# A change to a kernel

A Trainium2 kernel in Tile. Each change is traced through the code before it is run; then its result is given, and at the end why.

## The inputs

From the reference program:

~~~python
D_MODEL = 1024
BATCH = 1
SEQ = 512
DEPTH = 1
N_ATTN_HEADS = 8
HEAD_DIM = 64
D_ATTN = N_ATTN_HEADS * HEAD_DIM
MOBA_BLOCK = 256
MOBA_TOPK = 3
MOBA_QUERY_CHUNK = 32
SSM_GROUP = 16
D_SSM = D_MODEL - D_ATTN
N_SSM_GROUPS = D_SSM // SSM_GROUP
SSM_STATE = 64
DT_MIN = 1e-3
DT_MAX = 1e-1
D_MIX = D_ATTN + D_SSM
D_IN = 3 * D_ATTN + D_SSM
D_FF = 256 * ((8 * D_MODEL // 3 + 255) // 256)
RMS_EPS = 1e-6
NEG_INF = -1e30
kernel_name = 'hymba_moba_s5_macaron_layer'
_first_inputs = setup_inputs
_narrow_inputs = setup_inputs
~~~

The reference program's inputs, by name, type and shape:

~~~text
x: float32 [1, 512, 1024]
ffn1_pre_g: float32 [1, 1024]
ffn1_w_gate: float32 [1, 1024, 2816]
ffn1_w_up: float32 [1, 1024, 2816]
ffn1_w_down: float32 [1, 2816, 1024]
ffn1_post_g: float32 [1, 1024]
mix_pre_g: float32 [1, 1024]
w_in: float32 [1, 1024, 2048]
lam_re: float32 [1, 32, 64]
lam_im: float32 [1, 32, 64]
log_dt: float32 [1, 32]
b_re: float32 [1, 32, 64, 16]
b_im: float32 [1, 32, 64, 16]
c_re: float32 [1, 32, 16, 64]
c_im: float32 [1, 32, 16, 64]
d_skip: float32 [1, 32, 16]
w_glu: float32 [1, 512, 512]
b_glu: float32 [1, 512]
attn_out_g: float32 [1, 512]
ssm_out_g: float32 [1, 512]
w_out: float32 [1, 1024, 1024]
mix_post_g: float32 [1, 1024]
ffn2_pre_g: float32 [1, 1024]
ffn2_w_gate: float32 [1, 1024, 2816]
ffn2_w_up: float32 [1, 1024, 2816]
ffn2_w_down: float32 [1, 2816, 1024]
ffn2_post_g: float32 [1, 1024]
~~~

## The kernel

This version passes the check below. Parts that the changes do not touch are left out, as marked.

~~~python
import math
from contextlib import ExitStack
import numpy as np
import concourse.bass as bass
import concourse.tile as tile
from concourse import mybir
F32 = mybir.dt.float32
F32R = mybir.dt.float32r
AF = mybir.ActivationFunctionType
OP = mybir.AluOpType
AX = mybir.AxisListType
PSUM = bass.MemoryType.PSUM
P = 128
S = 512
D = 1024
F = 2816
NF = F // P
NK = D // P
EPS = 1e-6
H = 256
class Core:
    def __init__(self, tc, ctx):
        self.tc = tc
        self.nc = nc = tc.nc
        self.ctx = ctx
        self.const = ctx.enter_context(tc.tile_pool(name="const", bufs=1))
        self.ps = ctx.enter_context(tc.tile_pool(name="ps", bufs=8, space=PSUM))
        self.wk = ctx.enter_context(tc.tile_pool(name="wk", bufs=1))
        self.wp = ctx.enter_context(tc.tile_pool(name="wp", bufs=4))
        self.ident = self.const.tile([P, P], F32, name="ident")
        self.h = [self.const.tile([P, D], F32, name=f"h{t}") for t in range(4)]
        self.xh = self.const.tile([P, NK, S], F32R, name="xh")
        self.xl = self.const.tile([P, NK, S], F32R, name="xl")
        self.mhalf = self.const.tile([P, 1], F32, name="mhalf")
        nc.vector.memset(self.mhalf, -0.5)
        self.n = 0
    def bank(self, name):
        self.n += 1
        return self.ps.tile([P, 512], F32, tag="ps", name=f"{name}_{self.n}")
    def small(self, name, w=1):
        self.n += 1
        return self.wk.tile([P, w], F32, tag=f"sm{w}", bufs=16 if w == 1 else 8, name=f"{name}_{self.n}")
    def rsqrt(self, ss, add):
        v, rs = self.small("v"), self.small("rs")
        if ss.shape[1] == 2:
            self.nc.vector.scalar_tensor_tensor(v, ss[:, 0:1], add, ss[:, 1:2], op0=OP.add, op1=OP.add)
        else:
            self.nc.vector.tensor_reduce(v, ss, AX.X, OP.add)
            self.nc.vector.tensor_scalar(v, v, add, None, op0=OP.add)
        self.nc.gpsimd.tensor_tensor(rs, v, self.mhalf, OP.pow)
        return rs
    def t512(self, name):
        self.n += 1
        return self.wk.tile([P, 512], F32, tag="t512", bufs=6, name=f"{name}_{self.n}")
    def gain(self, row, scale=None):
        nc = self.nc
        self.n += 1
        g = self.wk.tile([P, D], F32, tag="g", bufs=2, name=f"g_{self.n}")
        self.tc.keep_in_program_order(nc.sync.dma_start(g, row.partition_broadcast(P)))
        if scale is not None:
            nc.vector.tensor_scalar(g, g, scale, None, op0=OP.mult)
        return g
    def load(self, src, w=1024):
        self.n += 1
        raw = self.wp.tile([P, 1024], F32, tag="w0", bufs=3, name=f"w0_{self.n}")[:, :w]
        self.nc.sync.dma_start(raw, src)
        return raw
    def weight(self, src, w=1024, raw=None, pool=None, eng=None):
        nc = self.nc
        if raw is None:
            raw = self.load(src, w)
        self.n += 1
        hi, lo = ((pool or self.wp).tile([P, 1024], F32R, tag=f"w{i}", name=f"w{i}_{self.n}")[:, :w] for i in (1, 2))
        nc.scalar.activation(hi, raw, AF.Copy)
        (eng or nc.vector).tensor_tensor(lo, raw, hi.bitcast(F32), OP.subtract)
        return hi, lo
    def pre_norm(self, t, g, on_dve=False):
        nc = self.nc
        ss = self.small("ss", 2)
        xn = [self.t512("xn") for _ in range(2)]
        with self.tc.high_priority(PRIO):
            for q in range(2):
                src = self.h[t][:, 512 * q:512 * q + 512]
                if on_dve:
                    nc.vector.tensor_tensor_reduce(xn[q], src, src, 1.0, 0.0, OP.mult, OP.add, ss[:, q:q + 1])
                else:
                    nc.scalar.activation(xn[q], src, AF.Square, accum_out=ss[:, q:q + 1])
            rs = self.rsqrt(ss, D * EPS)
            for q in range(2):
                c = slice(512 * q, 512 * q + 512)
                nc.vector.scalar_tensor_tensor(xn[q], self.h[t][:, c], rs, g[q] if isinstance(g, list) else g[:, c],
                                               op0=OP.mult, op1=OP.mult)
        def transposes():
            with self.tc.high_priority(PRIO):
                for q in range(2):
                    self.turn(t, q, xn[q])
        return transposes
    def turn(self, t, q, xn):
        nc = self.nc
        pt = self.bank("tp")
        for j in range(4):
            nc.tensor.transpose(pt[:, j * P:(j + 1) * P], xn[:, j * P:(j + 1) * P], self.ident)
        p3 = pt.rearrange("p (k c) -> p k c", k=4)
        hi, lo = (x[:, 4 * q:4 * q + 4, t * P:(t + 1) * P] for x in (self.xh, self.xl))
        nc.scalar.activation(hi, p3, AF.Copy)
        nc.vector.tensor_tensor(lo, p3, hi.bitcast(F32), OP.subtract)
    def mm3(self, out, ah, al, bh, bl, first, last):
        nc = self.nc
        nc.tensor.matmul(out, ah, bh, start=first, stop=False)
        nc.tensor.matmul(out, ah, bl, start=False, stop=False)
        nc.tensor.matmul(out, al, bh, start=False, stop=last)
    def proj_T(self, units, out, cols, ks=range(NK)):
        hi, lo = units
        c0, c1 = cols
        for k in ks:
            self.mm3(out[:, c0:c1], hi[:, k * P:(k + 1) * P], lo[:, k * P:(k + 1) * P],
                     self.xh[:, k, c0:c1], self.xl[:, k, c0:c1], k == 0, k == NK - 1)
    def halves(self, units, hooks):
        for half in range(2):
            for i, (u, pb) in enumerate(units):
                self.proj_T(u, pb, (half * H, half * H + H))
                if half == 0:
                    for f in hooks.get(i, ()):
                        f()
    def open_ffn(self, ctx, tab):
        def pool(name, c, bufs=1):
            self.n += 1
            return c.enter_context(self.tc.tile_pool(name=f"{name}_{self.n}", bufs=bufs, reuse_waits="tile"))
        self.hid = pool("hida", ctx)
        below, low, self.top = ExitStack(), ExitStack(), ExitStack()
        self.xsum = pool("xsum", below)
        self.filler = None
        if tab is not None:
            self.filler = tab.steps(pool("tab", self.top), self.nc.vector)
        def drain():
            for _ in self.filler or ():
                pass
            self.filler = None
            self.top.close()
            self.top = ExitStack()
        def first():
            drain()
            self.late = pool("hidb", low).tile([P, NF - HALF_F, S], F32, name=f"late_{self.n}")
            self.sum = pool("sum", self.top)
        def second():
            drain()
            p = pool("split", self.top, 3)
            if tab is not None:
                self.filler = tab.rest(pool("rest", self.top), self.xsum, self.nc.vector)
            return p
        def third():
            drain()
            low.close()
            below.close()
            return pool("last", self.top, LAST)
        self.open_first, self.open_second, self.open_third = first, second, third
    def ring(self, tag, n, dt):
        base = 3 if tag == "w0" else 4
        i = self.turns[tag] = self.turns.get(tag, -1) + 1
        self.n += 1
        own = i % (base + n) < base
        return (self.wp if own else self.sum).tile([P, 1024], dt, tag=tag, bufs=base if own else n, name=f"{tag}_{self.n}")
    def parts(self, src):
        nc = self.nc
        hi, lo = self.ring("w1", 1, F32R), self.ring("w2", 1, F32R)
        nc.scalar.activation(hi, src, AF.Copy)
        nc.vector.tensor_tensor(lo, src, hi.bitcast(F32), OP.subtract)
        return hi, lo
    def input_sums(self):
        nc = self.nc
        v = nc.vector
        self.n += 1
        tt = [self.xsum.tile([P, 2, 4, H], F32R, tag=f"t{i}", name=f"t{i}_{self.n}") for i in (1, 2, 4)]
        tt = [(t[:, 0], t[:, 1]) for t in tt]
        def at(x, a, b, r):
            return x[:, 4 * a + 2 * r:4 * a + 2 * r + 2, H * b:H * b + H]
        def whole(a, b, r):
            f = self.t512("b").rearrange("p (k c) -> p k c", k=2)
            v.tensor_tensor(f, at(self.xh, a, b, r).bitcast(F32), at(self.xl, a, b, r).bitcast(F32), OP.add)
            return f
        def sub(f, g, hi, lo):
            v.tensor_tensor(f, f, g, OP.subtract)
            nc.scalar.activation(hi, f, AF.Copy)
            v.tensor_tensor(lo, f, hi.bitcast(F32), OP.subtract)
        for r in range(2):
            t1, t2, t4 = ([x[:, 2 * r:2 * r + 2] for x in t] for t in tt)
            b11, b12 = whole(0, 0, r), whole(0, 1, r)
            sub(b12, b11, *t1)
            b22 = whole(1, 1, r)
            sub(b22, b12, *t2)
            b21 = whole(1, 0, r)
            sub(b21, b22, *t4)
        def third():
            for r in range(2):
                b22, b12 = whole(1, 1, r), whole(0, 1, r)
                sub(b22, b12, at(self.xh, 0, 1, r), at(self.xl, 0, 1, r))
        x = (self.xh, self.xl)
        return third, {1: (*x, 0, 0), 2: (*x, 4, 0), 3: (*x, 4, H), 7: (*x, 0, H),
                       5: (*tt[0], 0, 0), 6: (*tt[1], 0, 0), 4: (*tt[2], 0, 0)}
    def weight_sums(self, raws, spare):
        nc = self.nc
        v = nc.vector
        p, r = slice(0, 512), slice(512, 1024)
        w = [{} for _ in raws]
        for d, (ra, rb) in zip(w, raws):
            a = self.parts(ra)
            d[1], d[2] = (*a, 0), (*a, 4)
        for d, (ra, rb), s1 in zip(w, raws, spare):
            self.n += 1
            x = [self.sum.tile([P, 512], F32R, tag=f"s1{j}", bufs=2, name=f"s1{j}_{self.n}") for j in "hl"]
            v.tensor_tensor(s1, rb[:, p], rb[:, r], OP.add)
            nc.scalar.activation(x[0], s1, AF.Copy)
            v.tensor_tensor(x[1], s1, x[0].bitcast(F32), OP.subtract)
            d[5] = (*x, 0)
        for d, (ra, rb), s1 in zip(w, raws, spare):
            v.tensor_tensor(rb[:, p], ra[:, p], rb[:, p], OP.subtract)
            v.tensor_tensor(ra[:, p], s1, ra[:, p], OP.subtract)
            v.tensor_tensor(ra[:, r], ra[:, r], ra[:, p], OP.subtract)
            c = self.parts(ra)
            d[6], d[3] = (*c, 0), (*c, 4)
        for d, (ra, rb) in zip(w, raws):
            b = self.parts(rb)
            d[7], d[4] = (*b, 0), (*b, 4)
        return w
    def pairs(self, wgu, f0, hidden, sums, done):
        nc = self.nc
        v = nc.vector
        self.turns = {}
        lo, hi = slice(0, H), slice(H, 512)
        banks = [[self.bank(n) for n in ("c11", "c21", "c12", "p5")] for m in range(2)]
        for m in range(2):
            for i in (1, 2):
                nc.tensor.matmul(banks[m][i][:, lo], self.xh[:, 0, :P], self.xh[:, 0, lo], start=True, stop=True)
        third, x = sums
        for fa in range(f0, NF, 2):
# ... lines 236 to 243 left out
            def product(m, i, out, first, last):
                ah, al, ka = w[m][i]
                bh, bl, kb, c = x[i]
                for k in range(4):
                    s = slice((ka + k) * P, (ka + k + 1) * P)
                    t = slice(c, c + H)
                    for n, (l, r) in enumerate(((ah, bh), (ah, bl), (al, bh))):
                        nc.tensor.matmul(out, l[:, s], r[:, kb + k, t], start=first and k == 0 and n == 0,
                                         stop=last and k == 3 and n == 2, skip_group_check=True)
            p5, c22 = [None, None], [None, None]
            for i in (1, 5, 6, 2, 7, 3, 4):
                for m in range(2):
                    c11, c21, c12, tmp = (b[:, lo] for b in banks[m])
                    product(m, i, {1: c11, 2: c11, 5: tmp, 3: c12}.get(i, c21), i in (1, 5), i in (5, 2, 3, 4))
                    with self.tc.high_priority(PRIO):
                        if i == 1:
                            nc.scalar.activation(c21, c11, AF.Copy)
                        elif i == 5:
                            p5[m] = self.t512("p5")[:, lo]
                            nc.scalar.activation(p5[m], tmp, AF.Copy)
                        elif i == 6:
                            v.tensor_tensor(c12, c21, p5[m], OP.add)
                        elif i == 7:
                            c22[m] = self.t512("c22")[:, lo]
                            v.tensor_tensor(c22[m], c21, p5[m], OP.add)
                if i in (2, 7, 3, 4):
                    f, h = {2: (0, 0), 7: (1, 1), 3: (0, 1), 4: (1, 0)}[i]
                    src = c22 if i == 7 else [banks[m][{2: 0, 3: 2, 4: 1}[i]][:, lo] for m in range(2)]
                    done(fa + f, h, *src)
    def ffn(self, wgu, wd, gains, tail, hooks, first, direct, store=None):
        nc = self.nc
        hidden, gpost, pools, sums = [], [], [], []
        def evac(f, pg, pu):
            sg = self.t512("sg")
            h = self.hid.tile([P, S], F32, name=f"h{f}_{self.n}", tag=f"h{f}")
            nc.scalar.activation(sg, pg, AF.Silu)
            nc.vector.tensor_tensor(h, sg, pu, OP.mult)
            hidden.append(h)
            if f == 3:
                gpost.extend(gains())
            for _ in range(STEPS.get(f, 0)):
                next(self.filler or iter(()), None)
            if f == max(1, direct - 3):
                sums.append(self.input_sums())
            if f == direct - 2:
                self.open_first()
        NS = 2
        us = [(u, self.bank("gu")) for u in first]
        self.halves(us, hooks)
        for f in range(NS):
            evac(f, us[2 * f][1], us[2 * f + 1][1])
        for f in range(NS, direct):
            ug, uu = self.weight(wgu[f, 0]), self.weight(wgu[f, 1])
            pg, pu = self.bank("pg"), self.bank("pu")
            self.proj_T(ug, pg, (0, S))
            self.proj_T(uu, pu, (0, S))
            evac(f, pg, pu)
        hidden.extend(self.hid.tile([P, S], F32, name=f"h{f}_{self.n}", tag=f"h{f}") for f in range(direct, HALF_F))
        hidden.extend(self.late[:, f] for f in range(NF - HALF_F))
        def done(f, half, pg, pu):
            sg = self.t512("sg")[:, :H]
            c = slice(half * H, half * H + H)
            nc.scalar.activation(sg, pg, AF.Silu)
            nc.vector.tensor_tensor(hidden[f][:, c], sg, pu, OP.mult)
        self.pairs(wgu, direct, hidden, sums[0], done)
        pools.append(self.open_second())
        def split(k, pool, bufs):
            hi, lo = (pool.tile([P, S], F32R, tag=f"s{j}", bufs=bufs, name=f"s{j}_{self.n}") for j in "hl")
            nc.scalar.activation(hi, hidden[k], AF.Copy)
            nc.vector.tensor_tensor(lo, hidden[k], hi.bitcast(F32), OP.subtract)
            return hi, lo
        def mm(t, d, k, a, w):
            c = slice(d * 512, (d + 1) * 512)
            self.mm3(acc[t][d], a[0][:, t * P:(t + 1) * P], a[1][:, t * P:(t + 1) * P], w[0][:, c], w[1][:, c],
                     k == order[0], k == order[-1])
        order = [*range(HALF_F, NF), *range(HALF_F)]
        acc = [[self.bank("d") for d in range(2)] for t in range(4)]
        held = []
        for i, k in enumerate(order):
            if i == NF - HALF_F:
                pools.append(self.open_third())
            last = i >= NF - LAST
            a = split(k, pools[-1], 3 if len(pools) == 1 else LAST + 2)
# ... lines 327 to 353 left out
        left = []
# ... lines 355 to 363 left out
LAST = 5
DIRECT1 = 8
STEPS = {1: 1, 2: 1, 3: 2, 4: 2, 5: 4}
DIRECT2 = 4
PRIO = 400
HALF_F = 11
def lay_gate_up(wg, wu):
    def one(w):
        return w.reshape(NK, P, NF, P).transpose(2, 1, 0, 3).reshape(NF, P, NK * P)
    return np.ascontiguousarray(np.stack([one(wg), one(wu)], axis=1))
DRAM = bass.MemoryType.DRAM
E32 = float(np.float32(math.e))
EDEL = math.log(math.e) - math.log(E32)
MAGIC = 12582912.0
# ... lines 378 to 380 left out
PIF = 3.1415925
def cmul(eng, ore, oim, ar, ai, br, bi, t1, t2):
    eng.tensor_tensor(t1, ar, br, OP.mult)
    eng.tensor_tensor(t2, ai, bi, OP.mult)
    eng.tensor_tensor(ore, t1, t2, OP.subtract)
    eng.tensor_tensor(t1, ar, bi, OP.mult)
    eng.tensor_tensor(t2, ai, br, OP.mult)
    eng.tensor_tensor(oim, t1, t2, OP.add)
class Tables:
    def __init__(self, core, ctx, lam, bpad, bturn, cpad, dcol, i32):
        self.core, self.nc = core, core.nc
        self.lam, self.bpad, self.bturn, self.cpad, self.dcol, self.i32 = lam, bpad, bturn, cpad, dcol, i32
        dp = ctx.enter_context(core.tc.tile_pool(name="tabdram", bufs=1, space=DRAM))
        self.si = [dp.tile([4, P, 512], F32, name=f"si{j}") for j in range(2)]
        self.ca = [dp.tile([4, P, 512], F32, name=f"ca{j}") for j in range(2)]
        self.e = [dp.tile([4, P, 512], F32, name=f"e{j}") for j in range(2)]
        self.m = dp.tile([4, P, 224], F32, name="m")
        self.w = dp.tile([2, 4, 16 * P], F32, name="win")
        self.sm = core.const.tile([P, 16, 24], F32, name="ssm_small")
        self.ns = 0
    def s16(self):
        self.ns += 1
        return self.sm[:, :, self.ns - 1]
    def powe(self, x):
        nc = self.nc
        y, c = self.s16(), self.tmp
        nc.gpsimd.tensor_tensor(y, self.ebase, x, OP.pow)
        nc.vector.tensor_scalar(c, x, EDEL, 1.0, op0=OP.mult, op1=OP.add)
        nc.vector.tensor_tensor(y, y, c, OP.mult)
        return y
    def scalars(self, pool):
        nc = self.nc
        v = nc.vector
        self.tmp, self.ebase = self.s16(), self.s16()
        v.memset(self.ebase, E32)
        pk = pool.tile([P, 48], F32, name="lam")
        self.core.tc.keep_in_program_order(nc.sync.dma_start(pk, self.lam))
        lr, li, ldt = pk[:, 0:16], pk[:, 16:32], pk[:, 32:48]
        dt = self.powe(ldt)
# ... lines 420 to 426 left out
        v.tensor_scalar(n, ang, 1.0 / (2 * math.pi), MAGIC, op0=OP.mult, op1=OP.add)
        v.tensor_scalar(n, n, MAGIC, None, op0=OP.subtract)
        for c in (C1, C2, C3):
            v.scalar_tensor_tensor(ang, n, -c, ang, op0=OP.mult, op1=OP.add)
        v.tensor_scalar(ang, ang, PIF, -PIF, op0=OP.min, op1=OP.max)
        si, co = self.s16(), self.s16()
        nc.scalar.activation(si, ang, AF.Sin)
        nc.scalar.activation(co, ang, AF.Sin, scale=0.5)
# ... lines 435 to 455 left out
        t2 = self.s16()
        cmul(v, u2r, u2i, co, si, co, si, t, t2)
        cmul(v, self.u4r, self.u4i, u2r, u2i, u2r, u2i, t, t2)
    def steps(self, pool, vec):
        nc, core = self.nc, self.core
        self.scalars(pool)
        def bc(a, *n):
            a = a.unsqueeze(2) if len(n) == 1 else a
            return a.to_broadcast([P, 16, n[0]])
        win = pool.tile([P, 2, 4, 16], F32, name="win")
        wt = [pool.tile([P, 16], F32, name=f"wt{j}") for j in range(2)]
# ... lines 467 to 471 left out
        ab = [pool.tile([P, 16, 32], F32, name=f"ab{j}") for j in range(2)]
        t1, t2 = (pool.tile([P, 512], F32, name=f"tt{j}").rearrange("p (c x) -> p c x", c=16) for j in range(2))
        b0 = [pool.tile([P, 16, 32], F32, name=f"b0{j}") for j in range(2)]
        for j in range(2):
            core.tc.keep_in_program_order(nc.sync.dma_start(b0[j].rearrange("p c x -> p (c x)"), self.bpad[j]))
        cx = [pool.tile([P, 16, 5, 32], F32, name=f"cx{j}") for j in range(2)]
# ... lines 478 to 492 left out
        dc = pool.tile([P, 4], F32, name="dcol")
        core.tc.keep_in_program_order(nc.sync.dma_start(dc, self.dcol))
        i32 = pool.tile([P, 32], F32, name="i32")
        core.tc.keep_in_program_order(nc.sync.dma_start(i32, self.i32))
        pt = core.bank("si")
# ... lines 498 to 501 left out
        for q in range(4):
            mst = pool.tile([P, 224], F32, name=f"mst{q}")
# ... lines 504 to 517 left out
    def rest(self, pool, wide, vec):
        nc, core = self.nc, self.core
        tt = wide.tile([P, 2, 512], F32, tag="t4", name="ett")
        tt = [tt[:, j] for j in range(2)]
        et = [wide.tile([P, 16, P], F32, tag=f"t{j + 1}", name=f"e{j}") for j in range(2)]
# ... lines 523 to 537 left out
        for q in range(4):
            f, b = ([pool.tile([P, 512], F32, tag=f"{n}{j}", name=f"{n}{j}_{q}") for j in range(2)] for n in "fb")
# ... lines 540 to 544 left out
            t = [pool.tile([P, 512], F32, tag=f"st{j}", name=f"st{j}_{q}") for j in range(2)]
# ... lines 546 to 550 left out
PRIO_A = 5000
ORDER = """k0a X0 q0 X1 k0b v0 Y0 v1 S0 X2 v2 v3 S1 T0 Y1 k1a X3 k1b q1 P0 T1 q2a S2 Y2 S3 q2b P1 T2 k2 P2
T3 Y3 S4 S5 q3a q3b k3a k3b T4 P3 G0 S6 T5 S7 P4 G1 A0 T6 P5 G2 A1 P6 T7 G3 P7 A3 A2"""
def mixer(core, tab, wq, wv, ws, woa, woz, wg, cols, rmat, gpost, tail, hooks, ahead):
    nc, tc = core.nc, core.tc
    ctxl, ctxa, ctxb = ExitStack(), ExitStack(), ExitStack()
    DP = ctxl.enter_context(tc.tile_pool(name="mixd", bufs=1, space=DRAM))
    L = ctxl.enter_context(tc.tile_pool(name="mixl", bufs=1, reuse_waits="tile"))
    A = ctxa.enter_context(tc.tile_pool(name="mixa", bufs=1, reuse_waits="tile"))
    v = nc.vector
    cc = L.tile([P, 12], F32, name="cols")
    nc.sync.dma_start(cc, cols)
    ga, gz, bg = cc[:, 0:4], cc[:, 4:8], cc[:, 8:12]
    hb = L.tile([P, 4], F32, name="hb")
    v.tensor_scalar(hb, bg, 0.5, None, op0=OP.mult)
    rm = A.tile([P, 512], F32, name="rm")
    nc.sync.dma_start(rm, rmat)
    ones = L.tile([P, 1], F32, name="ones")
    v.memset(ones, 1.0)
    mh4 = L.tile([P, 4], F32, name="mh4")
    v.memset(mh4, -0.5)
    qs = L.tile([P, 4], F32, name="qs")
# ... lines 573 to 575 left out
    sd = DP.tile([4, P, 4, P], F32, name="sd")
    yd = DP.tile([4, P, 4, P], F32, name="yd")
    u4 = [A.tile([P, 4, P], F32, name=f"u4_{q}") for q in range(4)]
    quad = lambda name: core.t512(name).rearrange("p (c j) -> p c j", c=4)
    us = [(core.weight(ws[q]), core.bank("s")) for q in range(4)]
    core.halves(us, hooks)
    for q, (u, pb) in enumerate(us):
        sp = quad("sperm")
# ... lines 584 to 588 left out
    kl = [A.tile([P, S], F32R, name=f"kl{e}") for e in range(2)]
    for e in range(2):
        v.memset(kl[e][64 - 64 * e:128 - 64 * e].bitcast(F32), 0.0)
    def project(j, m, part):
        if part != "b":
            qk[j] = core.weight(wq[j, m]), core.bank("qk")
        u, pb = qk[j]
        core.proj_T(u, pb, (0, S), {"a": range(4), "b": range(4, 8)}.get(part, range(8)))
        if part == "a":
            return
        with tc.high_priority(PRIO_A):
            stack(j, m, pb)
    def stack(j, m, pb):
        for e in range(2):
            own, other = slice(64 * e, 64 * e + 64), slice(64 - 64 * e, 128 - 64 * e)
            t = qk[j, e] = A.tile([P, S], F32R, tag=f"qk{j}{e}", name=f"qk{j}{m}{e}")
            if j == 0:
                g = qs[own, m:m + 1]
                nc.scalar.activation(t[own], pb[own], AF.Copy, scale=g)
                v.scalar_tensor_tensor(t[other], pb[own], g, t[own].bitcast(F32), op0=OP.mult, op1=OP.subtract)
            else:
                nc.scalar.activation(t[own], pb[own], AF.Copy)
                nc.scalar.activation(t[other], pb[own], AF.Copy)
                v.tensor_tensor(kl[e][own], pb[own], t[own].bitcast(F32), OP.subtract)
    vn = [A.tile([P, 8, P], F32R, name=f"vn{t}") for t in range(4)]
# ... lines 614 to 617 left out
        hi, lo = core.weight(wv[u])
# ... lines 619 to 629 left out
    at = [L.tile([P, S], F32, name=f"at{m}") for m in range(4)]
    asum = L.tile([P, S], F32, name="asum")
# ... lines 632 to 634 left out
    def scores(hd):
# ... lines 636 to 638 left out
        sp = sps[hd] = A.tile([P, 1280], F32, tag="sp", bufs=2, name=f"sp{hd}")
# ... lines 640 to 655 left out
    def transposed(hd):
        sp = sps[hd]
        hi, lo = pts[hd] = [A.tile([P, 1280], F32R, tag=f"pt{j}", name=f"pt{j}{hd}") for j in range(2)]
# ... lines 659 to 686 left out
    yt = [L.tile([P, 4, P], F32, name=f"yt{q}") for q in range(4)]
    st = {}
    def state(q):
        def ld(src, tag):
            t = A.tile([P, 4, P], F32, tag=tag, bufs=2 if tag[:2] == "si" else 1, name=f"{tag}{q}")
            nc.sync.dma_start(t.rearrange("p a b -> p (a b)"), src)
            return t
# ... lines 694 to 701 left out
        t1, t2, t3, t4 = (quad("rt") for i in range(4))
# ... lines 703 to 709 left out
        hr, hi = (A.tile([P, 4, P], F32, tag=f"h{i}", name=f"h{i}_{q}") for i in range(2))
# ... lines 711 to 721 left out
        tm = A.tile([P, 4, P], F32, tag="tm", name=f"tm{q}")
# ... lines 723 to 726 left out
    def read(q):
        ca, tm, hr, hi = st[q]
        py = core.bank("y").rearrange("p (c j) -> p c j", c=4)
# ... lines 730 to 737 left out
        nc.scalar.activation(w, w, AF.Tanh, scale=math.sqrt(2 / math.pi))
        y4 = quad("y4")
        v.scalar_tensor_tensor(y4, w, 1.0, py, op0=OP.add, op1=OP.mult)
        nc.sync.dma_start(yd[q], y4)
        for c in range(4):
            nc.sync.dma_start(yt[q][32 * c:32 * c + 32], yd[q].rearrange("(t r) c j -> c r t j", t=4)[c])
    def split(src, gain, k):
        hi, lo = core.xh[:, k], core.xl[:, k]
        nc.scalar.activation(hi, src, AF.Copy, scale=gain)
        v.scalar_tensor_tensor(lo, src, gain, hi.bitcast(F32), op0=OP.mult, op1=OP.subtract)
    wgs, pu = [], []
    def glu(m):
        if m == 0:
            wgs.extend(core.weight(wg[i]) for i in range(2))
            for q in range(4):
                src = yt[q].rearrange("p t j -> p (t j)")
                nc.scalar.activation(core.xh[:, 4 + q], src, AF.Copy)
                v.tensor_tensor(core.xl[:, 4 + q], src, core.xh.bitcast(F32)[:, 4 + q], OP.subtract)
        pu.append(core.bank("u"))
        for q in range(4):
            whi, wlo = wgs[q // 2]
            c = (q % 2) * 512 + m * P
            core.mm3(pu[m], whi[:, c:c + P], wlo[:, c:c + P], core.xh[:, 4 + q], core.xl[:, 4 + q], q == 0, q == 3)
    order = ORDER
    ops = dict(v=project_v, X=state, Y=read, S=scores, T=transposed, P=weigh, G=glu,
               A=lambda m: split(at[m], ga[:, m:m + 1], m))
    for o in order.split():
        with tc.high_priority(PRIO_A) if o[0] in "STP" else ExitStack():
# ... lines 766 to 772 left out
    def token_scale(sums, mul, add):
        pb = core.bank("ss")
        for t in range(4):
            nc.tensor.matmul(pb[:, t:t + 1], sums[:, t * P:(t + 1) * P], ones, start=True, stop=True)
        vv, rs = core.small("vv", 4), core.small("rs4", 4)
        v.tensor_scalar(vv, pb[:, :4], mul, add, op0=OP.mult, op1=OP.add)
        nc.gpsimd.tensor_tensor(rs, vv, mh4, OP.pow)
        return rs
    ctxa.close()
    B = ctxb.enter_context(tc.tile_pool(name="mixb", bufs=1, reuse_waits="tile"))
    zsum = B.tile([P, S], F32, name="zsum")
    for m in range(4):
        th = B.tile([P, 4, P], F32, tag="th", bufs=2, name=f"th{m}")
        nc.scalar.activation(th.rearrange("p t j -> p (t j)"), pu[m], AF.Tanh, bias=hb[:, m:m + 1], scale=0.25)
        zn = B.tile([P, S], F32, tag="zn", bufs=2, name=f"zn{m}")
# ... lines 788 to 795 left out
    mt = [B.tile([P, D], F32, name=f"mt{t}") for t in range(4)]
    zp = ctxb.enter_context(tc.tile_pool(name="wz", bufs=4, reuse_waits="tile"))
# ... lines 798 to 800 left out
        pb = [core.bank("wo") for d in range(2)]
# ... lines 802 to 816 left out
    def finish(t):
        with tc.high_priority(PRIO):
            ss = core.small("ssm", 2)
            for d in range(2):
                nc.scalar.activation(core.t512("junk"), mt[t][:, d * 512:(d + 1) * 512], AF.Square, accum_out=ss[:, d:d + 1])
            rs = core.rsqrt(ss, D * EPS)
            for d in range(2):
                c = slice(d * 512, (d + 1) * 512)
                v.tensor_tensor(mt[t][:, c], mt[t][:, c], gpost[:, c], OP.mult)
                v.scalar_tensor_tensor(core.h[t][:, c], mt[t][:, c], rs, core.h[t][:, c], op0=OP.mult, op1=OP.add)
        return tail(t)
# ... lines 828 to 832 left out
    left = [finish(0)]
    half_out(1, 1)
    left.append(finish(1))
    half_out(2, 1)
    left[0]()
    left.append(finish(2))
    half_out(3, 0)
    left[1]()
    ahead()
    half_out(3, 1)
    left.append(finish(3))
    ctxb.close()
    ctxl.close()
    return left[2:]
def lay_cols(w):
    k, m = w.shape
    return np.ascontiguousarray(w.reshape(k // P, P, m // P, P).transpose(2, 1, 0, 3).reshape(m // P, P, k))
def lay_rows(w, n):
    k, m = w.shape
    return np.ascontiguousarray(w.reshape(k // (P * n), n, P, m).transpose(0, 2, 1, 3).reshape(k // (P * n), P, n * m))
def lay_pair(x):
    return x.reshape(16, 2, 64).transpose(1, 2, 0).reshape(P, 16)
def lay_pad(x):
    y = np.zeros((2, 64, 16, 2, 16), x.dtype)
    z = x.reshape(16, 2, 64, 16)
    for g in range(2):
        y[g, :, :, g] = z[:, g].transpose(1, 0, 2)
    return y.reshape(P, 512)
def _lay(i):
    a = {k: np.asarray(v)[0] for k, v in i.items()}
    win, wo = a["w_in"], a["w_out"]
    out = dict(x=a["x"], ident=np.eye(P, dtype=np.float32))
    for f in (1, 2):
        n = f"ffn{f}_"
        out[f"wgu{f}"] = lay_gate_up(a[n + "w_gate"], a[n + "w_up"])
        out[f"wd{f}"] = a[n + "w_down"].reshape(NF, P, D)
    out["gains"] = np.stack([a[n] for n in ("ffn1_pre_g", "ffn1_post_g", "mix_pre_g", "mix_post_g", "ffn2_pre_g", "ffn2_post_g")])
    rel = np.arange(512)[None, :] - 384 - np.arange(P)[:, None]
    out["rmat"] = np.where(rel <= 0, rel, -1e30).astype(np.float32)
    out["i32"] = np.tile(np.eye(32, dtype=np.float32), (4, 1))
    out["lam"] = np.concatenate([lay_pair(a["lam_re"]), lay_pair(a["lam_im"]),
                                 lay_pair(np.repeat(a["log_dt"][:, None], 64, 1))], 1)
    out["bpad"] = np.stack([lay_pad(a["b_re"]), lay_pad(a["b_im"])])
    turn = out["bpad"].reshape(2, P, 16, 32).transpose(0, 3, 2, 1).reshape(2, 32, 16 * P)
    out["bturn"] = np.tile(turn, (1, 4, 1))
    out["cpad"] = np.stack([lay_pad(a["c_re"].transpose(0, 2, 1)), lay_pad(a["c_im"].transpose(0, 2, 1))])
    out["dcol"] = a["d_skip"].reshape(4, P).T
    out["cols"] = np.concatenate([a[n].reshape(4, P).T for n in ("attn_out_g", "ssm_out_g", "b_glu")], 1)
    out["wq"] = np.stack([lay_cols(win[:, :512]), lay_cols(win[:, 512:1024])])
    out["wv"] = lay_rows(win[:, 1024:1536], 2)
    out["ws"] = lay_cols(win[:, 1536:])
    for j, n in enumerate(("woa", "woz")):
        out[n] = np.stack([lay_rows(wo[512 * j:512 * j + 512, d * 512:d * 512 + 512], 2) for d in range(2)])
    out["wg"] = lay_rows(a["w_glu"], 2)
    return {k: np.ascontiguousarray(v) for k, v in out.items()}
WARM = (19, 3, 8, 3)
def layer(tc, ctx, a, out):
    nc = tc.nc
    c = Core(tc, ctx)
    sctx = ExitStack()
    sp = sctx.enter_context(tc.tile_pool(name="start", bufs=1))
    one = nc.const_aps.tensor(1.0, [P, 256], mybir.dt.bfloat16)
    row = sp.tile([1, D], F32, name="g0row")
    r32 = sp.tile([1, P], F32, name="r32")
    nc.vector.memset(r32, 32.0)
    gains = a["gains"]
    nc.sync.dma_start(c.h[0], a["x"][:P])
    nc.sync.dma_start(row, gains[0:1])
    nc.sync.dma_start(c.h[1], a["x"][P:2 * P])
    nc.sync.dma_start(c.ident, a["ident"])
    raws = [c.load(a["wgu1"][0, j]) for j in range(2)]
    for t in range(2, 4):
        nc.sync.dma_start(c.h[t], a["x"][t * P:(t + 1) * P])
    raws += [c.load(a["wgu1"][1, j]) for j in range(2)]
    tab = Tables(c, ctx, a["lam"], a["bpad"], a["bturn"], a["cpad"], a["dcol"], a["i32"])
    warm = c.bank("warm")
    def warm_up(n):
        for _ in range(n):
            nc.tensor.matmul(warm[:, :256], one[:, :P], one, start=True, stop=True)
    g = [c.bank("g0") for _ in range(2)]
    with tc.manual_schedule(engines={mybir.EngineType.DVE, mybir.EngineType.Activation}):
        warm_up(WARM[0])
        for q in range(2):
            nc.tensor.matmul(g[q], r32, row[:, 512 * q:512 * q + 512], start=True, stop=True)
        warm_up(WARM[1])
        ss, xn = [c.small("ss", 2) for t in range(2)], [[c.t512("xn") for q in range(2)] for t in range(2)]
        w0 = [c.wp.tile([P, 1024], F32R, tag=f"w{i}", name=f"first{i}") for i in (1, 2)]
        col = lambda q: slice(512 * q, 512 * q + 512)
        def square(t, q):
            src = c.h[t][:, col(q)]
            if t == 0 and q == 1:
                nc.vector.tensor_tensor_reduce(xn[t][q], src, src, 1.0, 0.0, OP.mult, OP.add, ss[t][:, q:q + 1])
            else:
                nc.scalar.activation(xn[t][q], src, AF.Square, accum_out=ss[t][:, q:q + 1])
        def scaled(t, q):
            nc.vector.scalar_tensor_tensor(xn[t][q], c.h[t][:, col(q)], rs[t], g[q], op0=OP.mult, op1=OP.mult)
        def split0(q):
            nc.scalar.activation(w0[0][:, col(q)], raws[0][:, col(q)], AF.Copy)
            nc.gpsimd.tensor_tensor(w0[1][:, col(q)], raws[0][:, col(q)], w0[0][:, col(q)].bitcast(F32), OP.subtract)
        square(0, 0)
        square(0, 1)
        rs = [c.rsqrt(ss[0], D * EPS)]
        square(1, 0)
        square(1, 1)
        scaled(0, 0)
        scaled(0, 1)
        rs.append(c.rsqrt(ss[1], D * EPS))
        c.turn(0, 0, xn[0][0])
        warm_up(WARM[3])
        split0(0)
        scaled(1, 0)
        scaled(1, 1)
        c.turn(0, 1, xn[0][1])
        split0(1)
        warm_up(WARM[2])
        c.turn(1, 0, xn[1][0])
        c.turn(1, 1, xn[1][1])
        first = [w0, c.weight(None, raw=raws[1])]
        left = [c.pre_norm(2, g)]
        first.append(c.weight(None, raw=raws[2]))
        left.append(c.pre_norm(3, g, on_dve=True))
        first.append(c.weight(None, raw=raws[3]))
    sctx.close()
    gn = []
    def load_gains():
        gn.append(c.gain(gains[2], 32.0))
        return [c.gain(gains[1])]
    with ExitStack() as s:
        c.open_ffn(s, tab)
        left = c.ffn(a["wgu1"], a["wd1"], load_gains, lambda t: c.pre_norm(t, gn[0]), {1: left[:1], 2: left[1:]},
                     first, DIRECT1)
    gp, gn = c.gain(gains[3], 32.0), c.gain(gains[4], 32.0)
    first = []
    left = mixer(c, tab, *(a[n] for n in ("wq", "wv", "ws", "woa", "woz", "wg", "cols", "rmat")), gp,
                 lambda t: c.pre_norm(t, gn), {0: left[:1], 2: left[1:]},
                 lambda: first.extend(c.weight(a["wgu2"][f, j]) for f in range(2) for j in range(2)))
    with ExitStack() as s:
        c.open_ffn(s, None)
        c.ffn(a["wgu2"], a["wd2"], lambda: [c.gain(gains[5])], None, {0: left[:1], 2: left[1:]}, first, DIRECT2, out)
def kernel(**inputs):
    import concourse.bacc as _bacc
    from concourse.bass_utils import run_bass_kernel_spmd as _run
    arrays = _lay(inputs)
    nc = _bacc.Bacc("TRN2", target_bir_lowering=False, num_devices=1, dynamic_dma_scratch_size=1024)
    aps = {n: nc.dram_tensor("in_" + n, x.shape, mybir.dt.from_np(x.dtype), kind="ExternalInput").ap()
           for n, x in arrays.items()}
    out = nc.dram_tensor("out_h", (S, D), F32, kind="ExternalOutput").ap()
    with tile.TileContext(nc, schedule_with_timeline_sim=True) as tc, tc.manual_schedule(engines={mybir.EngineType.PE, mybir.EngineType.Pool}), ExitStack() as ctx:
        layer(tc, ctx, aps, out)
    r = _run(nc, [{"in_" + n: x for n, x in arrays.items()}], core_ids=[0])
    return r.results[0]["out_h"].reshape(1, S, D)
~~~

## The check

Each version is built for the chip and then run in the instruction-level simulator with its race detector on. The run must end, and the outputs must be finite and agree with the reference within bounds. A version can fail by a data race, a semaphore race, a deadlock, NaN or inf, wrong values, a read of memory that it has not written, or a refusal by the build. The simulator fills memory that was never written with NaN and refuses most reads of bytes that still belong to an earlier tile. Tile gives a tile its slot at its first write; tiles of one tag take their slots in the order in which the code first writes them, while other ready work may be reordered; a deadlock over slots is found when the kernel is built.

## Change 1, to the kernel above

~~~diff
--- before.py
+++ after.py
@@ -34,12 +34,13 @@
         self.mhalf = self.const.tile([P, 1], F32, name="mhalf")
         nc.vector.memset(self.mhalf, -0.5)
         self.n = 0
+        self.xf = None
     def bank(self, name):
         self.n += 1
         return self.ps.tile([P, 512], F32, tag="ps", name=f"{name}_{self.n}")
     def small(self, name, w=1):
         self.n += 1
-        return self.wk.tile([P, w], F32, tag=f"sm{w}", bufs=16 if w == 1 else 8, name=f"{name}_{self.n}")
+        return self.wk.tile([P, w], F32, tag=f"sm{w}", bufs=12 if w == 1 else 8, name=f"{name}_{self.n}")
     def rsqrt(self, ss, add):
         v, rs = self.small("v"), self.small("rs")
         if ss.shape[1] == 2:
@@ -104,6 +105,65 @@
         hi, lo = (x[:, 4 * q:4 * q + 4, t * P:(t + 1) * P] for x in (self.xh, self.xl))
         nc.scalar.activation(hi, p3, AF.Copy)
         nc.vector.tensor_tensor(lo, p3, hi.bitcast(F32), OP.subtract)
+    def open_x(self, ctx, gcol):
+        pool = ctx.enter_context(self.tc.tile_pool(name="xf", bufs=1, reuse_waits="tile"))
+        self.xf = [pool.tile([P, NK, H], F32, name=f"xf{j}") for j in range(2)]
+        self.gcol = gcol
+    def turn_x(self, t, q, rows):
+        nc = self.nc
+        pt = self.bank("tp")
+        for j in range(4):
+            nc.tensor.transpose(pt[:, j * P:(j + 1) * P], rows[:, j * P:(j + 1) * P], self.ident)
+        k = slice(4 * q, 4 * q + 4)
+        f = self.xf[t // 2][:, k, t % 2 * P:t % 2 * P + P]
+        nc.vector.tensor_tensor(f, pt.rearrange("p (k c) -> p k c", k=4),
+                                self.gcol[:, k].unsqueeze(2).to_broadcast([P, 4, P]), OP.mult)
+        nc.scalar.activation(self.xh[:, k, t * P:(t + 1) * P], f, AF.Copy)
+    def low_x(self, t, q):
+        k = slice(4 * q, 4 * q + 4)
+        c = slice(t * P, (t + 1) * P)
+        f = self.xf[t // 2][:, k, t % 2 * P:t % 2 * P + P]
+        self.nc.vector.tensor_tensor(self.xl[:, k, c], f, self.xh[:, k, c].bitcast(F32), OP.subtract)
+    def norm_x(self, t, on_dve=False):
+        nc = self.nc
+        ss = self.small("ss", 2)
+        xn = [self.t512("xn") for _ in range(2)]
+        with self.tc.high_priority(PRIO):
+            for q in range(2):
+                self.square(t, q, xn[q], ss, on_dve)
+            rs = self.rsqrt(ss, D * EPS)
+            for q in range(2):
+                nc.scalar.activation(xn[q], self.h[t][:, 512 * q:512 * q + 512], AF.Copy, scale=rs)
+        def transposes():
+            with self.tc.high_priority(PRIO):
+                for q in range(2):
+                    self.turn_x(t, q, xn[q])
+                    self.low_x(t, q)
+        return transposes
+    def square(self, t, q, junk, ss, on_dve):
+        src = self.h[t][:, 512 * q:512 * q + 512]
+        if on_dve:
+            self.nc.vector.tensor_tensor_reduce(junk, src, src, 1.0, 0.0, OP.mult, OP.add, ss[:, q:q + 1])
+        else:
+            self.nc.scalar.activation(junk, src, AF.Square, accum_out=ss[:, q:q + 1])
+    def late_norm(self, banks):
+        nc = self.nc
+        v = nc.vector
+        diag = self.t512("diag")
+        for t in range(2):
+            v.tensor_scalar(diag[:, t * P:(t + 1) * P], self.ident, self.rs[t], None, op0=OP.mult)
+        pb = self.bank("rs")
+        nc.tensor.matmul(pb[:, :H], nc.const_aps.tensor(1.0, [P, P], F32), diag[:, :H], start=True, stop=True)
+        rsb = self.t512("rsb")[:, :H]
+        nc.scalar.activation(rsb, pb[:, :H], AF.Copy)
+        for b in banks:
+            v.tensor_tensor(b[:, :H], b[:, :H], rsb, OP.mult)
+        for q in range(2):
+            k = slice(4 * q, 4 * q + 4)
+            f = self.xf[0][:, k]
+            v.tensor_tensor(f, f, rsb.unsqueeze(1).to_broadcast([P, 4, H]), OP.mult)
+            nc.scalar.activation(self.xh[:, k, :H], f, AF.Copy)
+            v.tensor_tensor(self.xl[:, k, :H], f, self.xh[:, k, :H].bitcast(F32), OP.subtract)
     def mm3(self, out, ah, al, bh, bl, first, last):
         nc = self.nc
         nc.tensor.matmul(out, ah, bh, start=first, stop=False)
@@ -115,13 +175,22 @@
         for k in ks:
             self.mm3(out[:, c0:c1], hi[:, k * P:(k + 1) * P], lo[:, k * P:(k + 1) * P],
                      self.xh[:, k, c0:c1], self.xl[:, k, c0:c1], k == 0, k == NK - 1)
-    def halves(self, units, hooks):
+    def halves(self, units, hooks, by_part=False):
         for half in range(2):
             for i, (u, pb) in enumerate(units):
-                self.proj_T(u, pb, (half * H, half * H + H))
+                if half == 0 and i == 0 and by_part:
+                    pairs = ((u[0], self.xh), (u[0], self.xl), (u[1], self.xh))
+                    for n, (a, b) in enumerate(pairs):
+                        for k in range(NK):
+                            self.nc.tensor.matmul(pb[:, :H], a[:, k * P:(k + 1) * P], b[:, k, :H],
+                                                  start=n == 0 and k == 0, stop=n == 2 and k == NK - 1)
+                else:
+                    self.proj_T(u, pb, (half * H, half * H + H))
                 if half == 0:
                     for f in hooks.get(i, ()):
                         f()
+            if half == 0 and by_part:
+                self.late_norm([pb for u, pb in units])
     def open_ffn(self, ctx, tab):
         def pool(name, c, bufs=1):
             self.n += 1
@@ -172,6 +241,23 @@
         self.n += 1
         tt = [self.xsum.tile([P, 2, 4, H], F32R, tag=f"t{i}", name=f"t{i}_{self.n}") for i in (1, 2, 4)]
         tt = [(t[:, 0], t[:, 1]) for t in tt]
+        x = (self.xh, self.xl)
+        moving = {1: (*x, 0, 0), 2: (*x, 4, 0), 3: (*x, 4, H), 7: (*x, 0, H),
+                  5: (*tt[0], 0, 0), 6: (*tt[1], 0, 0), 4: (*tt[2], 0, 0)}
+        if self.xf is not None:
+            (b11, b21), (b12, b22) = ((f[:, 0:4], f[:, 4:8]) for f in self.xf)
+            self.xf = None
+            def parts(f, hi, lo):
+                nc.scalar.activation(hi, f, AF.Copy)
+                v.tensor_tensor(lo, f, hi.bitcast(F32), OP.subtract)
+            v.tensor_tensor(b22, b22, b12, OP.subtract)
+            v.tensor_tensor(b12, b12, b11, OP.subtract)
+            parts(b12, *tt[0])
+            v.tensor_tensor(b11, b22, b11, OP.add)
+            parts(b11, *tt[1])
+            v.tensor_tensor(b21, b21, b11, OP.subtract)
+            parts(b21, *tt[2])
+            return lambda: parts(b22, x[0][:, 0:4, H:], x[1][:, 0:4, H:]), moving
         def at(x, a, b, r):
             return x[:, 4 * a + 2 * r:4 * a + 2 * r + 2, H * b:H * b + H]
         def whole(a, b, r):
@@ -194,9 +280,7 @@
             for r in range(2):
                 b22, b12 = whole(1, 1, r), whole(0, 1, r)
                 sub(b22, b12, at(self.xh, 0, 1, r), at(self.xl, 0, 1, r))
-        x = (self.xh, self.xl)
-        return third, {1: (*x, 0, 0), 2: (*x, 4, 0), 3: (*x, 4, H), 7: (*x, 0, H),
-                       5: (*tt[0], 0, 0), 6: (*tt[1], 0, 0), 4: (*tt[2], 0, 0)}
+        return third, moving
     def weight_sums(self, raws, spare):
         nc = self.nc
         v = nc.vector
@@ -283,13 +367,13 @@
                 gpost.extend(gains())
             for _ in range(STEPS.get(f, 0)):
                 next(self.filler or iter(()), None)
-            if f == max(1, direct - 3):
+            if f == max(1, direct - (4 if self.xf is not None else 3)):
                 sums.append(self.input_sums())
             if f == direct - 2:
                 self.open_first()
         NS = 2
         us = [(u, self.bank("gu")) for u in first]
-        self.halves(us, hooks)
+        self.halves(us, hooks, self.xf is not None)
         for f in range(NS):
             evac(f, us[2 * f][1], us[2 * f + 1][1])
         for f in range(NS, direct):
@@ -396,7 +480,7 @@
         self.e = [dp.tile([4, P, 512], F32, name=f"e{j}") for j in range(2)]
         self.m = dp.tile([4, P, 224], F32, name="m")
         self.w = dp.tile([2, 4, 16 * P], F32, name="win")
-        self.sm = core.const.tile([P, 16, 24], F32, name="ssm_small")
+        self.sm = core.const.tile([P, 16, 22], F32, name="ssm_small")
         self.ns = 0
     def s16(self):
         self.ns += 1
@@ -867,6 +951,7 @@
         out[f"wgu{f}"] = lay_gate_up(a[n + "w_gate"], a[n + "w_up"])
         out[f"wd{f}"] = a[n + "w_down"].reshape(NF, P, D)
     out["gains"] = np.stack([a[n] for n in ("ffn1_pre_g", "ffn1_post_g", "mix_pre_g", "mix_post_g", "ffn2_pre_g", "ffn2_post_g")])
+    out["g0col"] = a["ffn1_pre_g"].reshape(NK, P).T
     rel = np.arange(512)[None, :] - 384 - np.arange(P)[:, None]
     out["rmat"] = np.where(rel <= 0, rel, -1e30).astype(np.float32)
     out["i32"] = np.tile(np.eye(32, dtype=np.float32), (4, 1))
@@ -885,74 +970,55 @@
         out[n] = np.stack([lay_rows(wo[512 * j:512 * j + 512, d * 512:d * 512 + 512], 2) for d in range(2)])
     out["wg"] = lay_rows(a["w_glu"], 2)
     return {k: np.ascontiguousarray(v) for k, v in out.items()}
-WARM = (19, 3, 8, 3)
+WARM = (19, 3, 6)
 def layer(tc, ctx, a, out):
     nc = tc.nc
     c = Core(tc, ctx)
-    sctx = ExitStack()
-    sp = sctx.enter_context(tc.tile_pool(name="start", bufs=1))
+    sx = ExitStack()
     one = nc.const_aps.tensor(1.0, [P, 256], mybir.dt.bfloat16)
-    row = sp.tile([1, D], F32, name="g0row")
-    r32 = sp.tile([1, P], F32, name="r32")
-    nc.vector.memset(r32, 32.0)
     gains = a["gains"]
     nc.sync.dma_start(c.h[0], a["x"][:P])
-    nc.sync.dma_start(row, gains[0:1])
+    nc.sync.dma_start(c.ident, a["ident"])
+    gcol = c.const.tile([P, NK], F32, name="gcol")
+    nc.sync.dma_start(gcol, a["g0col"])
     nc.sync.dma_start(c.h[1], a["x"][P:2 * P])
-    nc.sync.dma_start(c.ident, a["ident"])
     raws = [c.load(a["wgu1"][0, j]) for j in range(2)]
     for t in range(2, 4):
         nc.sync.dma_start(c.h[t], a["x"][t * P:(t + 1) * P])
     raws += [c.load(a["wgu1"][1, j]) for j in range(2)]
     tab = Tables(c, ctx, a["lam"], a["bpad"], a["bturn"], a["cpad"], a["dcol"], a["i32"])
     warm = c.bank("warm")
+    c.open_x(sx, gcol)
     def warm_up(n):
         for _ in range(n):
             nc.tensor.matmul(warm[:, :256], one[:, :P], one, start=True, stop=True)
-    g = [c.bank("g0") for _ in range(2)]
     with tc.manual_schedule(engines={mybir.EngineType.DVE, mybir.EngineType.Activation}):
         warm_up(WARM[0])
-        for q in range(2):
-            nc.tensor.matmul(g[q], r32, row[:, 512 * q:512 * q + 512], start=True, stop=True)
-        warm_up(WARM[1])
-        ss, xn = [c.small("ss", 2) for t in range(2)], [[c.t512("xn") for q in range(2)] for t in range(2)]
+        nc.vector.tensor_scalar(gcol, gcol, 32.0, None, op0=OP.mult)
+        for t in range(2):
+            for q in range(2):
+                c.turn_x(t, q, c.h[t][:, 512 * q:512 * q + 512])
+            warm_up(WARM[1 + t])
         w0 = [c.wp.tile([P, 1024], F32R, tag=f"w{i}", name=f"first{i}") for i in (1, 2)]
         col = lambda q: slice(512 * q, 512 * q + 512)
-        def square(t, q):
-            src = c.h[t][:, col(q)]
-            if t == 0 and q == 1:
-                nc.vector.tensor_tensor_reduce(xn[t][q], src, src, 1.0, 0.0, OP.mult, OP.add, ss[t][:, q:q + 1])
-            else:
-                nc.scalar.activation(xn[t][q], src, AF.Square, accum_out=ss[t][:, q:q + 1])
-        def scaled(t, q):
-            nc.vector.scalar_tensor_tensor(xn[t][q], c.h[t][:, col(q)], rs[t], g[q], op0=OP.mult, op1=OP.mult)
-        def split0(q):
+        for q in range(2):
             nc.scalar.activation(w0[0][:, col(q)], raws[0][:, col(q)], AF.Copy)
-            nc.gpsimd.tensor_tensor(w0[1][:, col(q)], raws[0][:, col(q)], w0[0][:, col(q)].bitcast(F32), OP.subtract)
-        square(0, 0)
-        square(0, 1)
-        rs = [c.rsqrt(ss[0], D * EPS)]
-        square(1, 0)
-        square(1, 1)
-        scaled(0, 0)
-        scaled(0, 1)
-        rs.append(c.rsqrt(ss[1], D * EPS))
-        c.turn(0, 0, xn[0][0])
-        warm_up(WARM[3])
-        split0(0)
-        scaled(1, 0)
-        scaled(1, 1)
-        c.turn(0, 1, xn[0][1])
-        split0(1)
-        warm_up(WARM[2])
-        c.turn(1, 0, xn[1][0])
-        c.turn(1, 1, xn[1][1])
+        for q in range(2):
+            for t in range(2):
+                c.low_x(t, q)
+        for q in range(2):
+            nc.vector.tensor_tensor(w0[1][:, col(q)], raws[0][:, col(q)], w0[0][:, col(q)].bitcast(F32), OP.subtract)
         first = [w0, c.weight(None, raw=raws[1])]
-        left = [c.pre_norm(2, g)]
+        left = [c.norm_x(2)]
         first.append(c.weight(None, raw=raws[2]))
-        left.append(c.pre_norm(3, g, on_dve=True))
+        left.append(c.norm_x(3, on_dve=True))
         first.append(c.weight(None, raw=raws[3]))
-    sctx.close()
+        c.rs = []
+        for t in range(2):
+            ss = c.small("ss", 2)
+            for q in range(2):
+                c.square(t, q, c.t512("junk"), ss, False)
+            c.rs.append(c.rsqrt(ss, D * EPS))
     gn = []
     def load_gains():
         gn.append(c.gain(gains[2], 32.0))
@@ -961,6 +1027,7 @@
         c.open_ffn(s, tab)
         left = c.ffn(a["wgu1"], a["wd1"], load_gains, lambda t: c.pre_norm(t, gn[0]), {1: left[:1], 2: left[1:]},
                      first, DIRECT1)
+    sx.close()
     gp, gn = c.gain(gains[3], 32.0), c.gain(gains[4], 32.0)
     first = []
     left = mixer(c, tab, *(a[n] for n in ("wq", "wv", "ws", "woa", "woz", "wg", "cols", "rmat")), gp,
~~~

### Trace

1. The diff, in order.
 - `Core.__init__`: adds `self.xf = None`. `small`: tag `sm1` goes from 16 slots to 12.
 - `open_x`: pool `xf`, two [128, 8, 256] F32 tiles, 8192 B each.
 - `turn_x`/`low_x`: transpose raw rows into a `ps` bank, multiply by `gcol` into `xf`, then write `xh` and `xl`.
 - `norm_x`/`square`: normalised rows through `t512`, and `ss` through `sm2`.
 - `late_norm`: `diag`, a bank `rs`, `rsb`; rescales four `gu` banks, `xf[0]`, and the low halves of `xh` and `xl`.
 - `halves`: `by_part` regroups unit 0 and calls `late_norm`.
 - `input_sums`: a branch that takes the sums from `xf` and sets `self.xf = None`. `evac`: its trigger now depends on `self.xf`.
 - `ssm_small`: 24 columns to 22. `g0col`: a new input. `layer`: new start, no `start` pool, `sx` closed after ffn 1.

2. Start. `turn_x(t, q, c.h[t][...])` reads `h` and `ident`, both loaded by DMA. `gcol` is loaded, then scaled in place by 32 before the first product. Four transposes fill 512 columns of one bank. VectorE takes one PSUM input and one SBUF input, and its output is SBUF. ScalarE then writes `xh[:, k, t*P:(t+1)*P]` and `low_x` writes `xl`. For t = 0 and 1 that covers columns 0 to 255, which is what half 0 reads. The new bytes all have writers.

3. Do slots run out in the manual block? `norm_x(2)` and `norm_x(3)` hold four `t512` tiles until the hooks. Two slots remain, and the four `junk` tiles have no later reader. `sm1` sees four `rsqrt` calls, eight tiles against 12 slots. `w1` and `w2` give four tiles each for the four units. `raws[3]` is the fourth `w0` tile on 3 slots and waits for `raws[0]`, whose readers come earlier. No cycle here.

4. `late_norm` arithmetic. `diag` holds `ident` times `rs[t]` in columns `t*P` onward. A ones matrix times it gives column sums, so every partition receives rs of token c. Only `:H` is written and only `:H` is read. The F32 result goes back into PSUM as a 4-byte write. Units 0 to 3 were computed on unnormalised x, and the product is linear, so scaling afterwards is right. The two `left` hooks run at i = 1 and 2, which puts columns 256 to 511 in place before half 1.

5. Does half 1's `start=True` destroy the rescaled half 0? The Trainium skill's PSUM page says that the first matmul's flag clears written bits over the bank and leaves the data. Half 0 is finished by then. `by_part` has one start (n = 0, k = 0) and one stop over 24 matmuls, one group on one bank. Values stand. Tile orders VectorE and TensorE on one bank, which also covers the collision.

6. `input_sums` algebra on `xf`. b22 becomes b22-b12, b12 becomes b12-b11, b11 becomes b22-b12+b11, and b21 becomes b21-b11(new). The old path gives t1 = b12-b11, t2 = b22-t1 = b22-b12+b11, and t4 = b21-t2. `third` yields b22-b12, where the old code gives `whole(1,1) - whole(0,1)`. Same quantities.

7. How often is it called? The trigger is `if f == max(1, direct - (4 if self.xf is not None else 3))`, evaluated in every `evac` with `direct` = 8.
 - f = 0 to 3: `xf` is set, target 4, no call.
 - f = 4: target 4, call. The new branch executes `self.xf = None`.
 - f = 5: `self.xf` is now None, target 8-3 = 5, call again, by the old branch.
 - f = 6, 7: target 5, no call; f = 6 runs `open_first`.
 So ffn 1 appends two entries to `sums`. ffn 2 has `direct` = 4 and `xf` None, target 1, one call.

8. Is the second call harmless? It begins with new tiles `tag=f"t{i}"` in `self.xsum`, opened by `pool("xsum", below)` with bufs = 1. The f = 4 tiles occupy the only slots of `t1`, `t2` and `t4`. `self.pairs(wgu, direct, hidden, sums[0], done)` uses the first entry, and `product` reads `x[5]`, `x[6]` and `x[4]` in every trip, up to the last `fa`. The first write of each second-generation tile, `nc.scalar.activation(hi, f, AF.Copy)`, must therefore wait for the last matmuls of `pairs`.

9. Can that wait be satisfied? In the second call `whole` takes `t512` tiles, 6 slots.
 - r = 0: b11 and b12 are written; `sub(b12, b11, *t1)` subtracts, then its copy blocks, so b12 stays held and b11 frees. b22 waits for `t2` and b21 for `t4`. Held: 3.
 - r = 1: the same tiles, other k rows. b12, b22 and b21 are held in turn. Held: 6, free: 0.
 The next `t512` tile in code order is `sg` of `evac(6)`. Tiles of one tag are first written in code order, so `sg` cannot overtake. It waits for the six.

10. Could TensorE reach the end of `pairs` without `sg`? `nc.scalar.activation(sg, pg, AF.Silu)` reads the bank of f = 6, so `pg` and `pu` of f = 6 and 7 keep four of eight banks. `pairs` first writes banks 1 and 2 for both m, four more. `product(0, 1, c11, ...)` needs a ninth. TensorE is in manual order and stops. Even with spare banks, `done` takes an `sg` in the first trip. The cycle is: second t1/t2/t4, then the end of `pairs`, then banks, then `sg`, then the b tiles, then second t1/t2/t4. Reordering on VectorE or ScalarE breaks none of these edges.

11. Remaining places. Adding up to the 1024 B scratch: const 51136, wk about 21376, wp 45056, xf 16384, hid 22528, xsum 24576, late 22528, giving 203584 B. The `sum` pool adds at least 16384 B (`w1`, `w2`, `s1h`, `s1l`), making 219968 of about 228,200 B, a little under 229376-1024. Its `w0` share lies in lines left out of `pairs`, so the total cannot be closed. Whether 22 columns suffice for `s16` rests on lines left out of `scalars`. `xf` opens before `hid` and closes after it, in stack order.

12. Weighing. The start, the late scale and the new sums give right values as traced. The repeated `input_sums` at f = 5 closes a slot cycle on every schedule, and it should be found when the kernel is built. A lack of space is possible but not shown. The forecast is a deadlock.

Verdict before the run: it deadlocks (chance of passing: 4 in 100).

### Result

The version deadlocked.

~~~text
DeadlockException: Deadlock detected!
Tile t1_86_967 (needed by I-975, InstActivation from kernel.py::269) is waiting for a slot of tag 't1' of pool 'xsum_34' (bufs=1); all of that tag's slots are held by t1_72_815.
Tile t2_86_968 (needed by I-980, InstActivation from kernel.py::269) is waiting for a slot of tag 't2' of pool 'xsum_34' (bufs=1); all of that tag's slots are held by t2_72_816.
Tile t4_86_969 (needed by I-985, InstActivation from kernel.py::269) is waiting for a slot of tag 't4' of pool 'xsum_34' (bufs=1); all of that tag's slots are held by t4_72_817.
Tile w0_171_1641 (needed by I-1642, InstDMACopy from kernel.py::324) is waiting for a slot of tag 'w0' of pool 'sum_103' (bufs=2); all of that tag's slots are held by w0_122_1165, w0_145_1401.
Tile sg_101_1066 (needed by I-1068, InstActivation from kernel.py::363) is waiting for a slot of tag 't512' of pool 'wk' (bufs=6); all of that tag's slots are held by b_88_972, b_89_977, b_90_982, b_92_989, b_93_994, b_94_999.
Tile c11_111_1147 (needed by I-1209, InstMatmult from kernel.py::335) is waiting for a slot of tag 'ps' of pool 'ps' (bufs=8); all of that tag's slots are held by c12_113_1149, c12_117_1153, c21_112_1148, c21_116_1152, pg_108_1090, pg_99_1016, pu_100_1017, pu_109_1091.
Tile w1_135_1203 (needed by I-1205, InstActivation from kernel.py::235) is waiting for a slot of tag 'w1' of pool 'wp' (bufs=4); all of that tag's slots are held by w1_123_1167, w1_125_1171, w1_129_1188, w1_131_1195.
Tile g_416_3911 (needed by I-3912, InstDMACopy from kernel.py::60) is waiting for a slot of tag 'g' of pool 'wk' (bufs=2); all of that tag's slots are held by g_63_720, g_64_723.
Tile w0_173_1645 (needed by I-1646, InstDMACopy from kernel.py::324) is waiting for a slot of tag 'w0' of pool 'wp' (bufs=3); all of that tag's slots are held by w0_146_1403, w0_147_1405, w0_148_1407.
[cut]
~~~

## Trying a fix

Steps 7 to 10 already found this fault. `t1_72_815` is the tile of f = 4; `t1_86_967` belongs to the repeated call at f = 5. The six `b_` tiles hold `t512` from `sg_101_1066`, and `c11_111_1147` lacks a bank. The message is cut. The repair must call `input_sums` once per ffn.

~~~diff
--- before.py
+++ after.py
@@ -368,5 +368,5 @@
             for _ in range(STEPS.get(f, 0)):
                 next(self.filler or iter(()), None)
-            if f == max(1, direct - (4 if self.xf is not None else 3)):
+            if not sums and f == max(1, direct - (4 if self.xf is not None else 3)):
                 sums.append(self.input_sums())
             if f == direct - 2:
~~~

With `not sums`, ffn 1 calls at f = 4 only and ffn 2 at f = 1 only, since each `ffn` starts an empty list. The second tiles of `t1`, `t2` and `t4` vanish, and `sg` finds slots. The message gives `sum` two `w0` slots, so step 11's total becomes 203584 + 24576 = 228160 B against about 228,200 B. It fits, by a thin margin. Left-out lines or a hidden race remain the risk, but the traced values hold. Chance of passing: 87 in 100.

The patched version passed the check.

The run confirms that `not sums` removes the slot cycle, with no second fault behind it in the simulator; the patched version was not run on a chip. The patch cures the fault for the check. It leaves one call per ffn and gives up no part of the change and no overlap. Working the target out once in `ffn`, before `evac` can run, would serve as well. The pass bears out that space suffices, not the size of the margin.

## Why change 1 failed

The deciding rule follows from Tile's slot rule and the message: a one-slot tag cannot turn over while its tile still has readers ahead that need the blocked work. A guard that reads state which the guarded call changes can fire twice and ask for that turnover. Before the change the target was `max(1, direct - 3)`, constant throughout an ffn, so each ffn called `input_sums` once.

On a chip. The build stops while the instructions are being ordered, so no program exists and nothing reaches a chip.

The trace in hindsight. The forecast was right. Step 7 decided it by evaluating the trigger again after `self.xf = None`; steps 8 to 10 hold and close the cycle.

Step 11 left two doubts, the `w0` share of `sum` and the 22 columns of `ssm_small`. The patched version keeps these pools and columns and passes, which settles both for the build. It also keeps the late scale and the new sums of steps 4 and 6, so their values stand in the simulator.

To carry over. When a once-only call inside a loop is triggered by a condition that the call itself changes, evaluate the condition again for every later trip. Then check whether a second call can get slots in tags whose slots all hold tiles that are still to be read.
